# A change to a kernel

A Trainium2 kernel in raw Bass. Each change is traced through the code before it is run; then its result is given, and at the end why.

## The inputs

From the reference program:

~~~python
D_MODEL = 2048
BATCH = 1
SEQ = 256
DEPTH = 1
N_MIXERS = 2
N_HEADS = 16
HEAD_DIM = 128
N_KV_GROUPS = 4
HEADS_PER_GROUP = N_HEADS // N_KV_GROUPS
CMP_BLOCK = 32
CMP_STRIDE = 16
CMP_HIDDEN = 2 * HEAD_DIM
SEL_BLOCK = 64
SEL_TOPK = 16
WINDOW = 512
Q_BLOCK = 128
N_GATES = 3
KV_WIDTH = N_KV_GROUPS * HEAD_DIM
NSA_IN_COLS = N_HEADS * HEAD_DIM + 6 * KV_WIDTH + N_GATES * N_HEADS
REL_BUCKETS = 32
REL_MAX_DIST = 128
SSM_GROUP = 16
SSM_GROUPS = D_MODEL // SSM_GROUP
SSM_STATE = 64
D_FF = ((8 * D_MODEL + 2) // 3 + 255) // 256 * 256
N_NSA_LAYERS = (DEPTH + N_MIXERS - 1) // N_MIXERS
N_S5_LAYERS = DEPTH // N_MIXERS
RMS_EPS = 1e-6
NEG_INF = -1e30
FORCE_SCORE = 1e9
MIX_WIDTH = D_MODEL
BLOCK = 128
EPS = 1e-6
SWA_HEADS = 16
SWA_KV_HEADS = 2
SWA_HEAD_DIM = 64
SWA_GROUP = SWA_HEADS // SWA_KV_HEADS
WINDOW_2 = 128
MLA_HEADS = 8
MLA_Q_RANK = 384
MLA_KV_RANK = 128
MLA_NOPE_DIM = 128
MLA_ROPE_DIM = 64
MLA_V_DIM = 128
MLA_QK_DIM = MLA_NOPE_DIM + MLA_ROPE_DIM
def setup_inputs(seed=0):
    out = dict(first_inputs(seed))
    for name, value in second_inputs(seed + 1).items():
        if name != "x":
            out[name + "_2"] = value
    return out
def setup_inputs(seed=0):
    import zlib
    import numpy as np
    out = dict(_drawn_inputs(seed))
    spreads = {}
    factors = {'mix_norm_g': 7.388,
     'ffn_norm_g': 4.024,
     'final_norm_g': 2.806,
     'cmp_pos_k': 8.0,
     'b_mod_2': 3.729,
     'attn_norm_g_2': 8.0,
     'swa_sinks_2': 45.867,
     'rel_bias_2': 3.033,
     'mla_q_norm_g_2': 8.0,
     'mla_kv_norm_g_2': 8.0,
     'mlp_norm_g_2': 6.159,
     'final_norm_g_2': 7.775}
    for name, (base, spread) in spreads.items():
        noise = np.random.default_rng([zlib.crc32(name.encode()), seed]).standard_normal(out[name].shape)
        drawn = base * np.exp(spread * noise) if base else spread * noise
        out[name] = __import__('jax').numpy.asarray(drawn.astype(out[name].dtype))
    for name, factor in factors.items():
        out[name] = (out[name] * factor).astype(out[name].dtype)
    return out
~~~

## The kernel

This version passes the check below. Parts that the changes do not touch are left out, as marked.

~~~python
import math
from collections import deque
import numpy as np
import concourse.bass as bass
from concourse import mybir
F32 = mybir.dt.float32
F32R = mybir.dt.float32r
ALU = mybir.AluOpType
ACT = mybir.ActivationFunctionType
AX_X = mybir.AxisListType.X
S = 256
D = 2048
KT = D // 128
# ... lines 14 to 16 left out
EPS = 1e-6
NRAW = 4
KB = 1024
# ... lines 20 to 56 left out
CMP = [("c", 0, 0, 0, 256)]
class Plan:
    def __init__(self):
        self.slabs, self.chunks, self.parts, self.order = [], [], [], []
# ... lines 61 to 70 stand in the diff
    def queue(self, *together):
        for i in range(max(len(s["list"]) for s in together)):
            for s in together:
                if i < len(s["list"]):
                    n = len(self.chunks)
                    _, _, nk, last = s["list"][i]
                    self.chunks.append(s["list"][i])
# ... lines 78 to 91 left out
    def uses(self, unit, *banks):
        for b in banks:
            self.bank_turn[unit, b] = self.bank_count[b]
            self.bank_count[b] += 1
    def put(self, *unit):
        self.order.append(unit)
# ... lines 98 to 101 left out
def make_plan():
    P = Plan()
    slab, queue, put = P.slab, P.queue, P.put
    w = "nsa_w_in"
    nsa = {kind: [slab(kind, i, w, 0, KT, c + 256 * i, 256, WIDE, "h1") for i in range(2)]
           for kind, c in (("kc", 2048), ("vc", 2560), ("ks", 3072), ("kw", 4096))}
    nsa["vs"] = slab("vs", 0, w, 0, KT, 3584, 512, TOK512, "h1")
    nsa["gl"] = slab("gl", 0, w, 0, KT, 5040, 128, [("f", 0, 0, 0, S)], "h1")
# ... lines 110 to 116 stand in the diff
    first["list"] = [(first, k, n, k == 12) for k, n in ((0, 2), (2, 2), (4, 4), (8, 4), (12, 4))]
    second["list"] = [(second, k, 4, k == 12) for k in (0, 4, 8, 12)]
# ... lines 119 to 122 left out
    queue(nsa["vs"])
# ... lines 124 to 128 left out
    def down(kind, w, row0, kts, x, pair=False):
# ... lines 130 to 140 left out
    ffn1, P.down1_end = [], []
    for s0, n in ((0, 12), (12, 10)):
# ... lines 143 to 150 left out
        P.down1z_up = len(P.parts)
        ffn1.append((up, down("down1" if s0 == 0 else "down1z", "ffn_w_out", 2 * s0, 2 * n, "hid1")))
        for s in ffn1[-1][1]:
            s["hid0"] = s0
        P.down1_end.append(len(P.parts))
    ffn1_end = len(P.parts)
    W = "w_in_2"
    sl_qa = [slab("qa", i, W, 0, KT, 256 * i, 256, WIDE, "h4", per=4) for i in range(2)]
# ... lines 159 to 171 stand in the diff
           for j in range(4)]
    for s in uq + ukv:
        queue(s)
    out2 = down("out2", "w_out_2", 0, KT, "h5", True)
    out2_end = len(P.parts)
    ffn2, P.down2_end = [], []
# ... lines 178 to 190 left out
    P.chunk_at, P.laid = {}, {}
    for n, (s, k, nk, _) in enumerate(P.chunks):
        P.chunk_at[n] = P.laid.get(s["w"], 0)
        P.laid[s["w"]] = P.chunk_at[n] + 128 * nk * s["nc"]
    P.nsa_end, P.out1_end, P.ffn1_end, P.in2_end, P.out2_end = nsa_end, out1_end, ffn1_end, in2_end, out2_end
# ... lines 196 to 212 left out
    side, later, every = deque(), [], []
# ... lines 214 to 216 left out
    normed = {"h4": 0, "h6": 0}
    flushing = []
    gemvs = deque((p, j) for p in range(6) for j in range(16))
    def unit(*u):
        P.uses(u, *BANKS_OF.get(u[0], ()))
        if u[0] == "ssq":
# ... lines 223 to 229 stand in the diff
        if u[0] == "rowcast":
            have["row"] = u[1]
            if u[1] == 1:
                put("rowkeep", 1)
        if u == ("rstd", 0):
            have["rstd"] = True
# ... lines 236 to 302 left out
        elif x in ("h2", "h3", "h5"):
# ... lines 304 to 314 left out
        which = {"down1z": "h4", "out2": "h6", "down2z": None}[s["kind"]]
# ... lines 316 to 338 left out
        kind, m0 = s["kind"], s["arg"]
# ... lines 340 to 347 left out
        if kind in ("kc", "vc", "ks", "kw", "q"):
# ... lines 349 to 373 left out
    P.part_of = part_of
# ... lines 375 to 379 left out
        s, k, nk, last = P.chunks[n]
# ... lines 381 to 461 left out
    P.split_no, P.put_no = {}, {}
# ... lines 463 to 465 left out
    P.hl_free = hl_free
# ... lines 467 to 543 left out
    st["rate"] = 0.8
# ... lines 545 to 556 stand in the diff
    st["rate"] = 2
# ... lines 558 to 568 left out
    def wait_ge(self, sem, v):
        if v > self.seen.get(sem.num, 0):
            self.seen[sem.num] = v
            self.e.wait_ge(sem, v)
def build(nc, A, out):
    P = make_plan()
    ORDER, SLABS, CHUNKS, PARTS = P.order, P.slabs, P.chunks, P.parts
# ... lines 576 to 579 left out
    for n, (s, k, nk, last) in enumerate(CHUNKS):
        slab_end[s["i"]] = part_end[n]
    at = [BASE]
    def sem(name):
        return nc.alloc_semaphore(name)
    def sb(name, shape, dt=F32, offset=None):
        size = int(np.prod(shape[1:])) * 4
        if offset is None:
            offset = at[0]
            at[0] += (size + 31) // 32 * 32
        return nc.alloc_sbuf_tensor_at("m_" + name, shape, dt, offset=offset)
    ident = sb("ident", [128, 128])
    ones = sb("ones", [128, 128])
# ... lines 593 to 595 left out
    G2c = sb("G2c", [128, 16])
    gates = sb("gates", [128, 3, 16, 4])
    rstd = sb("rstd", [128, S])
    std = sb("std", [128, S])
    w2 = sb("w2", [128, 2, 2, 128])
    hidT = sb("hidT", [128, 2, 2, 60])
# ... lines 602 to 607 stand in the diff
    relb = sb("relb", [33, 16])
    stat = sb("stat", [128, 3, 6, 4])
    cst = sb("cst", [128, 4, 32])
    rstdc = sb("rstdc", [128, 2])
    stdc = sb("stdc", [128, 2])
    rstd2c = sb("rstd2c", [128, 2])
# ... lines 614 to 621 left out
    X = sb("X", [128, 2, D], offset=big_at)
# ... lines 623 to 627 left out
    acc_at = at[0]
# ... lines 629 to 631 left out
    def un(name, shape, kb, dt=F32):
        return sb(name, shape, dt, offset=U + int(kb * KB))
# ... lines 634 to 638 left out
    vs = un("vs", [128, 2, 512], 24)
    vw = un("vw", [128, 2, 512], 28)
# ... lines 641 to 648 left out
    ZHL = [un(f"ZHL{i}", [128, 32, 2, 60], 32 * i, F32R) for i in range(2)]
# ... lines 650 to 661 left out
    SR = [un(f"SR{i}", [128, S], 72 + i) for i in range(2)]
# ... lines 663 to 665 left out
    XG = un("XG", [128, 2, D], 0)
    XGT = un("XGT", [128, KT, S], 16)
    qaT = un("qaT", [128, 8, S], 0)
    Kpad = un("Kpad", [128, 2, 2, S], 8)
# ... lines 670 to 688 stand in the diff
    JUNK2 = sb("JUNK2", [128, 512], offset=acc_at + 6 * KB)
    JUNK3 = un("JUNK3", [128, 512], 20)
    GROW2 = sb("GROW2", [128, D], offset=acc_at)
    region = [nc.alloc_psum_tensor(f"region{i}", [128, 2, 512], F32) for i in range(2)]
    bank = {i: nc.alloc_psum_tensor(f"bank{i}", [128, 512], F32) for i in range(4, 8)}
    ss = bank[6][:, 0:S]
    gate_rows = [nc.dram_tensor(n, [D], F32, kind="Internal").ap() for n in ("gate_out2", "gate_down2")]
    toep = [nc.dram_tensor(n, [16, 384], F32, kind="Internal").ap() for n in ("toepA", "toepB")]
    cols, bmod, posT = consts[:, 0:100], consts[:, 100:196], consts[:, 196:260]
    g_mix, g_ffn, g_fin, g_att2, g_mlp2, g_fin2 = [cols[:, 16 * i:16 * i + 16] for i in range(6)]
    gq, gkv = cols[:, 96:99], cols[:, 99:100]
# ... lines 700 to 703 left out
    l_biasA, l_biasB, l_rope, l_out = sem("l_biasA"), sem("l_biasB"), sem("l_rope"), sem("l_out")
    l_xrows, l_crow = sem("l_xrows"), sem("l_crow")
    l_row = [sem(n) for n in ("l_row_final", "l_row_out2", "l_row_down2", "l_row_final2")]
    l_gate = [sem("l_gate_out2"), sem("l_gate_down2")]
    p_first = sem("p_first")
    p_part, p_ssq, p_toep, p_gates, p_cmpturn = [sem(n) for n in (
        "p_part", "p_ssq", "p_toep", "p_gates", "p_cmpturn")]
    p_kcc, p_vcc, p_cscore, p_cturn, p_scores, p_turn, p_values, p_vrows, p_latent, p_xturn, p_row = [sem(n) for n in (
        "p_kcc", "p_vcc", "p_cscore", "p_cturn", "p_scores", "p_turn", "p_values", "p_vrows", "p_latent", "p_xturn", "p_row")]
    b_out = {b: sem(f"b_out{b}") for b in range(4, 8)}
# ... lines 714 to 727 stand in the diff
    o_step, o_sr, o_zero = sem("o_step"), sem("o_sr"), sem("o_zero")
    free_sem = {0: r_out[0], 1: r_out[1], "x": v_x}
    def halves(s):
        return [region[s["reg"]][:, b, :] for b in range(2)]
    def left(s):
        return region[s["reg"]][:, :, 0:S]
    def right(s):
        return region[s["reg"]][:, :, S:2 * S]
    def by_token(t, n):
        a = t[:, :]
        return bass.AP(tensor=a.tensor, offset=a.offset, ap=[list(a.ap[0]), [0, n], [1, S]])
# ... lines 739 to 744 left out
    def two(b):
        return b[:, :].rearrange("p (m s) -> p m s", m=2)
    def name_slab(kind, arg=0):
        return next(s for s in SLABS if s["kind"] == kind and s["arg"] == arg)
    def freed(kind, arg=0):
        s = name_slab(kind, arg)
        return free_sem[s["free"][0]], s["free"][1]
    def ready(kind, arg=0):
# ... lines 753 to 756 left out
    def filled(unit, b):
        return P.bank_turn[unit, b] + 1
# ... lines 759 to 762 left out
    def tensor_program(e):
# ... lines 764 to 767 left out
        def bank_empty(unit, b):
            w.wait_ge(b_out[b], turn_no(unit, b))
        def tile_of(s, kx):
# ... lines 771 to 788 left out
            elif x in ("h4", "h6"):
                w.wait_ge(a_norm, kx + (1 if x == "h4" else 17))
                w.wait_ge(v_norm, kx + (1 if x == "h4" else 17))
                xh, xl = HI[:, kx, :], LO[:, kx, :]
            elif x in ("hid1", "hid2"):
# ... lines 794 to 799 left out
                else:
# ... lines 801 to 807 stand in the diff
            tiles = [tile_of(s, k + kk) for kk in range(a, z)]
# ... lines 809 to 812 left out
            for i, (xh, _) in enumerate(tiles):
                for _, c, b, off, width in s["groups"]:
                    stop = fin and turn == 1 and i == z - a - 1
                    if pairs:
                        mm = e.matmul(region[s["reg"]][:, b, :], hi[:, i, c:c + 128],
                                      both[:, k + a + i, :, :].rearrange("p a s -> p (a s)"), start=k + a + i == 0, stop=stop,
                                      skip_group_check=True)
                    else:
                        mm = e.matmul(region[s["reg"]][:, b, 0:S], lo[:, i, c:c + 128], xh, start=False, stop=stop,
                                      skip_group_check=True)
            if turn == 1:
                mm.then_inc(p_part, 1)
        def weights(n, kk, half=0):
            s, k, nk, last = CHUNKS[n]
# ... lines 827 to 846 left out
            for g, (kind, c, b, off, width) in enumerate(s["groups"]):
# ... lines 848 to 863 left out
                for i, (wv, xv) in enumerate(((wh, xh), (wh, xl), (wl, xh))):
# ... lines 865 to 871 left out
                    mm = e.matmul(o, lhs, rhs, start=start and i == 0, stop=fin and i == 2, skip_group_check=True)
# ... lines 873 to 877 left out
        def scores(i):
            w.wait_ge(b_out[4], turn_no(("scores", i), 4))
            w.wait_ge(b_out[5], turn_no(("scores", i), 5))
            if i < 16:
# ... lines 882 to 885 left out
                pairs = [lambda blk, n, kT=kT: [(qT[:, i, 128 * blk:128 * blk + 128], kT[:, g, 0:n])] for kT in (ksT, kwT)]
            elif i < 24:
# ... lines 888 to 902 stand in the diff
                    for j, (lhs, rhs) in enumerate(pr):
                        mm = e.matmul(bk[:, o:o + n], lhs, rhs, start=j == 0, stop=j == len(pr) - 1, skip_group_check=True)
            mm.then_inc(p_scores, 1)
# ... lines 906 to 913 left out
        def values(i):
# ... lines 915 to 918 left out
            mm = []
# ... lines 920 to 950 left out
        def rows_turned(which, m0, halves=(0, 1)):
# ... lines 952 to 963 left out
        for name, *arg in ORDER:
# ... lines 965 to 1020 left out
            elif name == "vcc":
                bank_empty(("vcc",), 5)
                for g in range(4):
                    for k in range(2):
                        mm = e.matmul(bank[5][0:15, 128 * g:128 * g + 128], hidT[:, 1, k, 15 * g:15 * g + 15], w2[:, 1, k, :],
                                      start=k == 0, stop=k == 1, skip_group_check=True)
                mm.then_inc(p_vcc, 1)
            elif name == "cscore":
# ... lines 1029 to 1032 left out
                for b in range(2):
                    for i in range(4):
                        n = 15 * (4 * b + i)
                        mm = e.matmul(bank[6][:, n:n + 15], qT[:, 4 * g + i, 128 * b:128 * b + 128], kccT[:, 15 * g:15 * g + 15],
                                      start=n == 0, stop=True, skip_group_check=True)
                mm.then_inc(p_cscore, 1)
            elif name == "cturn":
                g, = arg
                w.wait_ge(v_cp, g + 1)
                bank_empty(("cturn", g), 6)
                e.transpose(bank[6][:, 0:128], Pc[:, 0, :, :], ident[:, :])
                e.transpose(bank[6][:, 128:256], Pc[:, 1, :, :], ident[:, :]).then_inc(p_cturn, 1)
            elif name == "vrows":
                w.wait_ge(*freed("ka"))
                bank_empty(("vrows",), 5)
# ... lines 1048 to 1059 stand in the diff
            return v_gained, m0 // 2 + h + 1
        return v_x, name_slab("out1" if which == "h3" else "out2", m0)["x0"] + h + 1
    def product_no(x, m):
        return (m + 1 if m < 2 else m // 2 + 2) + (9 if x == "h6" else 0)
    def turned_no(which, m0):
        return {"h3": 0, "h4": 4, "h6": 8}[which] + m0 // 4 + 1
# ... lines 1066 to 1092 left out
        n = load_no[what, index]
        return RAW[n % NRAW], l_raw[n % NRAW], 16 * (n // NRAW + 1)
# ... lines 1095 to 1101 stand in the diff
        e.dma_start(consts[:, 0:16], A["columns"][:, 0:16]).then_inc(l_gain, 16)
        e.dma_start(consts[:, 16:260], A["columns"][:, 16:260]).then_inc(l_consts, 16)
        w.wait_ge(v_set, 1)
# ... lines 1105 to 1117 stand in the diff
                return
            w.wait_ge(p_part, slab_end[s["i"]])
            if kind in ("vs", "vw"):
                w.wait_ge(v_rstd, 1)
                dst = vs if kind == "vs" else vw
                if kind == "vs":
                    w.wait_ge(l_table[0], 16)
                e.activation(dst[:, 0, :], reg[0][:, :], ACT.Copy, scale=rstdc[:, 0:1])
                e.activation(dst[:, 1, :], reg[1][:, :], ACT.Copy, scale=rstdc[:, 1:2]).then_inc(out_sem, 1)
# ... lines 1127 to 1144 left out
            elif kind == "glu":
# ... lines 1146 to 1148 left out
                e.activation(quarter_of(HT, h), right(s), ACT.Copy).then_inc(a_right, 1)
            elif kind == "relu":
                h = s["hid"]
                w.wait_ge(p_values, 32)
# ... lines 1153 to 1181 stand in the diff
                i, = arg
                w.wait_ge(l_gain, 16)
                w.wait_ge(l_x[i], 16)
                for m in range(*XTILES[i]):
                    ins = e.activation(HI[:, m, :], xT[:, m, :], ACT.Copy, scale=g_mix[:, m:m + 1])
                ins.then_inc(a_h1, 1)
            elif name == "split":
                u, = arg
                n, a, z = PARTS[u]
                ncol = CHUNKS[n][0]["nc"]
# ... lines 1192 to 1204 left out
            elif name == "square":
# ... lines 1206 to 1209 left out
                e.activation(SQ[j % 2][:, :, :], xT[:, 4 * j:4 * j + 4, :], ACT.Square).then_inc(a_sq, 1)
# ... lines 1211 to 1213 left out
            elif name == "toep":
                w.wait_ge(p_toep, 1)
                e.activation(R16a[:, :], bank[5][0:16, 0:384], ACT.Copy).then_inc(b_out[5], 1)
                e.activation(R16b[:, :], bank[7][0:16, 0:384], ACT.Copy).then_inc(b_out[7], 1)
            elif name == "rstd":
                r, = arg
# ... lines 1220 to 1241 stand in the diff
                for b in range(2):
                    for br in range(3):
                        o = gates[:, br, :, b] if br == 0 else gates[:, 1, :, 2 * (1 - b) + br - 1]
                        src = bank[5][:, 128 * b + 80 + 16 * br:128 * b + 96 + 16 * br]
                        ins = e.activation(o, src, ACT.Sigmoid, scale=rstdc[:, b:b + 1])
# ... lines 1247 to 1253 stand in the diff
                        ins = e.activation(Vpad2[:, kv, par, :, 64 * par:64 * par + 64], src[:, :, 64 * kv:64 * kv + 64], ACT.Copy)
                ins.then_inc(b_out[5], 1)
            elif name == "zsplit":
                kv, = arg
                w.wait_ge(o_z, kv + 1)
                e.activation(ZHL[kv][:, :, 0, :], Z[:, :, :], ACT.Copy).then_inc(a_zhi, 1)
            elif name == "cmpend":
                kv, = arg
                w.wait_ge(p_part, slab_end[f"cmp{kv}"])
                e.activation(ZR[kv][0:120, :], bank[4][0:120, 0:256], ACT.Copy).then_inc(b_out[4], 1)
            elif name == "cmpturn":
                kv, = arg
                w.wait_ge(p_cmpturn, kv + 1)
                e.activation(hidT[:, kv, :, :], block_sums(1), ACT.Copy).then_inc(a_cright, 1)
            elif name == "gelu":
                kv, = arg
# ... lines 1270 to 1381 left out
            elif name == "final":
                m0, = arg
                w.wait_ge(v_rstd, 2)
                for h in range(2):
                    ins = e.activation(X[:, h, 128 * m0:128 * m0 + 512], XG[:, h, 128 * m0:128 * m0 + 512], ACT.Copy,
                                       scale=rstdc[:, h:h + 1])
                ins.then_inc(a_final, 1)
            elif name == "norm":
                x, m = arg
                w.wait_ge(v_ht, product_no(x, m))
                w.wait_ge(p_part, P.ffn1_end if x == "h4" else P.out2_end)
                sh = mod[:, m:m + 1] if x == "h4" else mod[:, 48 + m:49 + m]
                e.activation(HI[:, m, :], HT[m % 8 // 4][:, m % 4, :], ACT.Identity, bias=sh).then_inc(a_norm, 1)
            elif name == "warm":
                e.activation(spare[:, :], epsc[:, :], ACT.Sqrt)
            elif name == "stat4":
                h, = arg
                w.wait_ge(v_stat, 4 + h)
# ... lines 1400 to 1406 stand in the diff
                w.wait_ge(v_store, 3 * h + 2)
                e.dma_start(out_rows[:, h, 512:1024], YROW[:, h, 512:1024]).then_inc(l_out, 16)
    def vector_program(e):
        w = Waits(e)
# ... lines 1411 to 1416 stand in the diff
        def step(ins):
            ins.then_inc(v_step, 1)
# ... lines 1419 to 1435 stand in the diff
            if kind in ("out1", "down1", "down1z"):
                w.wait_ge(l_xrows, 16)
                w.wait_ge(a_sumsq, {"out1": 0, "down1": 8, "down1z": 8}[kind])
                w.wait_ge(p_xturn, {"out1": 0, "down1": 4, "down1z": 4}[kind])
                for h in hs:
                    e.tensor_tensor(X[:, h, c], reg[h][:, :], X[:, h, c], ALU.add).then_inc(v_x, 1)
            else:
# ... lines 1443 to 1446 left out
                else:
                    w.wait_ge(l_row[2], 16)
                    w.wait_ge(a_sumsq, 32)
                    w.wait_ge(p_xturn, 12)
                for h in hs:
                    e.tensor_tensor(GATED[:, h, :], reg[h][:, :], GROW[:, c], ALU.mult).then_inc(v_gmul, 1)
                for h in hs:
                    n_gated[0] += 1
                    w.wait_ge(v_gmul, n_gated[0])
# ... lines 1456 to 1462 stand in the diff
                w.wait_ge(a_right, s["wide"])
            if kind in ("kc", "vc", "ks", "kw", "q"):
                dst = feat_tiles(s)
                e.tensor_tensor(dst, left(s), dst, ALU.add).then_inc(out_sem, 1)
            elif kind == "qa":
                dst = feat_tiles(s)
                e.scalar_tensor_tensor(dst, left(s), 0.125, dst, ALU.mult, ALU.add).then_inc(out_sem, 1)
# ... lines 1470 to 1475 left out
                w.wait_ge(out_sem, s["free"][1])
                w.wait_ge(b_out[6], filled(("rowcast", 1), 6))
                e.tensor_tensor(sa, sa, by_token(rstd, 2), ALU.mult).then_inc(v_scaled, 1)
            elif kind == "glu":
# ... lines 1480 to 1482 left out
                w.wait_ge(out_sem, s["free"][1])
# ... lines 1484 to 1486 left out
                e.tensor_tensor(ht, ht, quarter_of(SA, h), ALU.mult).then_inc(v_hid, 1)
            elif kind == "relu":
                h = s["hid"]
                sa = quarter_of(SA, h)
                e.tensor_tensor(sa, left(s), sa, ALU.add).then_inc(out_sem, 1)
                w.wait_ge(out_sem, s["free"][1])
                w.wait_ge(a_hid, h - 3)
                w.wait_ge(v_hidlo, h - 3)
# ... lines 1495 to 1508 stand in the diff
                i, = arg
# ... lines 1510 to 1516 left out
            elif name == "split":
                u, = arg
                n, a, z = PARTS[u]
                ncol = CHUNKS[n][0]["nc"]
# ... lines 1521 to 1537 left out
            elif name == "feat":
                s = SLABS[arg[0]]
                dst = feat_tiles(s)
                w.wait_ge(r_out[s["reg"]], s["free"][1])
                w.wait_ge(v_rstd, 1)
                e.scalar_tensor_tensor(dst, dst, 128.0 ** -0.5 if s["kind"] == "q" else 1.0, by_token(rstd, 2), ALU.mult,
                                       ALU.mult).then_inc(v_feat, 1)
            elif name == "hid":
# ... lines 1546 to 1550 left out
                e.tensor_tensor(lo, quarter_of(HT, h), hi.bitcast(F32), ALU.subtract).then_inc(v_hidlo, 1)
            elif name == "rstd":
                r, = arg
                w.wait_ge(*sum_read(r))
# ... lines 1555 to 1572 stand in the diff
                raw, landing, value = raw_of("g", (p, j))
# ... lines 1574 to 1576 left out
                e.tensor_tensor_reduce(out=raw[:, :], in0=raw[:, :], in1=CROW[:, :], scale=1.0, scalar=bmod[:, c:c + 1],
                                       op0=ALU.mult, op1=ALU.add, accum_out=mod[:, c:c + 1]).then_inc(v_mod, 1)
            elif name == "zsplit":
                kv, = arg
                w.wait_ge(o_z, kv + 1)
                w.wait_ge(a_zhi, kv + 1)
                e.tensor_tensor(ZHL[kv][:, :, 1, :], Z[:, :, :], ZHL[kv][:, :, 0, :].bitcast(F32), ALU.subtract).then_inc(v_zlo, 1)
            elif name == "cmpturn":
                kv, = arg
# ... lines 1586 to 1636 left out
            elif name == "soft1":
# ... lines 1638 to 1644 left out
                else:
                    w.wait_ge(a_sumsq, 24)
                if i < 16:
                    w.wait_ge(l_biasA, 64)
                elif i < 24:
                    w.wait_ge(l_biasB, 16)
# ... lines 1651 to 1656 stand in the diff
                        table = biasA[:, i, :] if i < 16 else biasB[:, 2 * (i - 16) + br, :]
                        bias = from_right(table, 255, 256) if blk else from_right(table, 127, 128)
                    else:
# ... lines 1660 to 1666 stand in the diff
                w.wait_ge(b_out[4], filled(("scores", i), 4))
                some = slice(0, 4) if i < 24 else slice(0, 3, 2)
                e.tensor_scalar(stt[:, 1, some], stt[:, 0, some], -1.0, None, ALU.mult).then_inc(v_nm, 1)
                if 16 <= i < 24:
                    w.wait_ge(v_nm, i + 1)
                    e.tensor_tensor(stt[:, 4, :], stt[:, 1, :], SK[:, i - 16, :], ALU.add).then_inc(v_sk, 1)
# ... lines 1673 to 1776 left out
            elif name == "norm":
# ... lines 1778 to 1793 left out
                if n:
                    r = 2 if x == "h4" else 3
                    root = by_token(rstd, n)
                    if m < 2:
                        w.wait_ge(p_row, r)
                        root = bank[6][:, 0:S].rearrange("p (m s) -> p m s", m=1)
                    else:
                        w.wait_ge(b_out[6], filled(("rowcast", r), 6))
                    w.wait_ge(b_out[4 + first % 4 // 2], filled(("xturn", x, first // 4 * 4), 4 + first % 4 // 2))
                    if first >= 8:
                        w.wait_ge(a_norm, base + first - 6)
                        w.wait_ge(v_norm, base + first - 6)
                    e.tensor_tensor(HT[first % 8 // 4][:, first % 4:first % 4 + n, :], XGT[:, first:first + n, :], root,
                                    ALU.mult).then_inc(v_ht, 1)
                if m > 0 and m != 2:
                    low(m - 1)
                if m == KT - 1:
# ... lines 1811 to 1817 stand in the diff
                    e.tensor_scalar(y, y, rstdc[:, h:h + 1], None, ALU.mult).then_inc(v_store, 1)
    def gpsimd_program(e):
# ... lines 1820 to 1838 left out
        for name, *arg in ORDER:
# ... lines 1840 to 1881 left out
            elif name == "gate":
                p, = arg
                w.wait_ge(v_mod, 16 * p + 16)
                dst = gate_rows[p // 3]
# ... lines 1886 to 1901 left out
            elif name == "qrzero":
                w.wait_ge(v_ht, product_no("h4", 15))
                e.dma_start(cosT[:, :], A["c_cos"]).then_inc(l_rope, 16)
                e.dma_start(causal[:, :], A["c_causal"]).then_inc(l_rope, 16)
                e.dma_start(sinT[:, :], A["c_sin"]).then_inc(l_rope, 16)
# ... lines 1907 to 1916 stand in the diff
        w = Waits(e)
        for n, (what, index) in enumerate(P.loads):
# ... lines 1919 to 1929 left out
            if what == "w":
                s, k, nk, _ = CHUNKS[index]
                cells = nk * s["nc"]
                src, dst = chunk_of(A[s["w"]], P.chunk_at[index], cells), raw[:, 0:cells]
            else:
                p, j = index
                src, dst = A["w_mod_2"][16 * p + j], raw[:, :]
# ... lines 1937 to 1964 left out
def lay_out(inputs):
    arrays = {n: np.ascontiguousarray(inputs[n]) for n in IN_NAMES}
    P = make_plan()
    for name in P.laid:
        w = arrays[name][0]
# ... lines 1970 to 1976 stand in the diff
    arrays["x_rows"] = np.ascontiguousarray(arrays["x"][0].reshape(2, 128, D).transpose(1, 0, 2))
    arrays["x"] = np.ascontiguousarray(arrays["x"][0].T.reshape(KT, 128, S).transpose(1, 0, 2))
# ... lines 1979 to 1987 left out
def kernel(**inputs):
# ... lines 1989 to 1993 left out
    A = {}
    for name, a in arrays.items():
        A[name] = nc.dram_tensor(f"in_{name}", a.shape, F32, kind="ExternalInput").ap()
# ... lines 1997 to 2000 left out
~~~

## The check

Each version is built for the chip and then run in the instruction-level simulator with its race detector on. The run must end, and the outputs must be finite and agree with the reference within bounds. A version can fail by a data race, a semaphore race, a deadlock, NaN or inf, wrong values, a read of memory that it has not written, or a refusal by the build. The simulator fills memory that was never written with NaN and refuses most reads of bytes that still belong to an earlier tile.

## Change 1, to the kernel above

~~~diff
--- before.py
+++ after.py
@@ -61,10 +61,10 @@
         self.loads = []
         self.bank_turn = {}
         self.bank_count = {b: 0 for b in range(4, 8)}
-    def slab(self, kind, arg, w, row0, kts, c0, ncol, groups, x, per=None, base=0):
+    def slab(self, kind, arg, w, row0, kts, c0, ncol, groups, x, per=None, base=0, cols=None):
         per = per or max(1, min(8, 2048 // ncol))
         s = dict(tail={("down1z", 12): 1, ("out2", 12): 1, ("down2z", 12): 2}.get((kind, arg), 0), i=len(self.slabs), kind=kind, arg=arg, w=w, row0=row0, kts=kts, c0=c0, nc=ncol,
-                 groups=groups, x=x, base=base, reg=len(self.slabs) % 2)
+                 groups=groups, x=x, base=base, cols=cols or slice(c0, c0 + ncol), reg=len(self.slabs) % 2)
         s["list"] = [(s, k, min(per, kts - k), k + per >= kts) for k in range(0, kts, per)]
         self.slabs.append(s)
         return s
@@ -110,7 +110,7 @@
     nsa["vw"] = slab("vw", 0, w, 0, KT, 4608, 512, TOK512, "h1")
     nsa["q"] = [slab("q", i, w, 0, KT, 256 * i, 256, WIDE, "h1") for i in range(8)]
     cmps = [dict(i=f"cmp{kv}", kind="cmp", arg=kv, w=("cmp_w1_k", "cmp_w1_v")[kv], row0=0, kts=32, c0=0, nc=256,
-                 groups=CMP, x="z", tail=0) for kv in range(2)]
+                 groups=CMP, x="z", tail=0, cols=slice(0, 256)) for kv in range(2)]
     for s in cmps:
         s["list"] = [(s, k, 8, k == 24) for k in range(0, 32, 8)]
     first, second = nsa["kc"]
@@ -159,13 +159,19 @@
     sl_ka = slab("ka", 0, W, 0, KT, 1024, 256, [("f", 0, 0, 0, S), ("f", 128, 0, 256, S)], "h4")
     sl_qa += [slab("qa", i, W, 0, KT, 256 * i, 256, WIDE, "h4") for i in range(2, 4)]
     sl_cq = slab("cq", 0, W, 0, KT, 1280, 384, [("f", 0, 0, 0, S), ("f", 128, 0, 256, S), ("f", 256, 1, 0, S)], "h4", per=4)
-    sl_ckv = slab("ckv", 0, W, 0, KT, 1664, 192, [("f", 0, 0, 0, S), ("f", 64, 0, 256, S)], "h4")
+    sl_ckv = slab("ckv", 0, W, 0, KT, 1664, 256, [("f", 0, 0, 0, S), ("f", 128, 1, 0, S)], "h4",
+                  cols=[*range(1664, 1856), *range(1824, 1856), *range(1792, 1824)])
     queue(sl_qa[0], sl_qa[1])
     for s in (sl_ka, sl_qa[2], sl_qa[3], sl_cq, sl_ckv):
         queue(s)
     in2_end = len(P.parts)
-    uq = [slab("uq", j, "w_uq_2", 0, 3, 384 * j, 384,
-               [("f", 0, 0, 0, S), ("f", 192, 0, 256, S), ("f", 64, 1, 0, S), ("f", 256, 1, 256, S)], "cq", per=3)
+    def uq_columns(j):
+        nope = [192 * h + c for h in (2 * j, 2 * j + 1) for c in range(128)]
+        rope = [192 * h + 128 + c for h in (2 * j, 2 * j + 1) for c in range(64)]
+        return nope + rope + [c ^ 32 for c in rope]
+    uq = [slab("uq", j, "w_uq_2", 0, 3, 0, 512,
+               [("f", 0, 0, 0, S), ("f", 128, 0, 256, S), ("f", 256, 1, 0, S), ("f", 384, 1, 256, S)], "cq", per=3,
+               cols=uq_columns(j))
           for j in range(4)]
     ukv = [slab("ukv", j, "w_ukv_2", 0, 1, 512 * j, 512,
                 [("f", 0, 0, 0, S), ("f", 256, 0, 256, S), ("v0", 0, 1, 0, 256), ("v1", 0, 1, 256, 256)], "ckv", per=1)
@@ -223,7 +229,7 @@
             if u[1] == 0:
                 P.uses(("sum", 0), 6)
         elif u[0] == "latent":
-            P.uses(("sum", 3 + u[1]), 6)
+            P.uses(("sum", 3), 6)
         put(*u)
         if u[0] == "xturn" and u[1] == "h3":
             have["h3"] = u[2] + 4
@@ -545,12 +551,9 @@
     attention(16, 0, 8, False, "h5")
     run(*sl_qa[2:4])
     run(sl_cq)
-    put("latsq", 0)
-    later.append(("latent", 0))
     run(sl_ckv)
     flush("h5")
-    put("latsq", 1)
-    later.append(("latent", 1))
+    later.append(("latent",))
     run(*uq)
     drain()
     run(*ukv)
@@ -602,6 +605,9 @@
     kccT = sb("kccT", [128, 60])
     epsc = sb("epsc", [128, 1])
     eps2c = sb("eps2c", [128, 1])
+    eps192c = sb("eps192c", [128, 1])
+    stdl = sb("stdl", [128, 4])
+    rstdl = sb("rstdl", [128, 4])
     sinkr = sb("sinkr", [128, 16])
     SK = sb("SK", [128, 8, 4])
     rela = sb("rela", [33, 16])
@@ -670,19 +676,18 @@
     Vpad2 = un("Vpad2", [128, 2, 2, 2, 128], 12)
     CQH = un("CQH", [128, 4, S], 16, F32R)
     CQL = un("CQL", [128, 4, S], 20, F32R)
-    krp = un("krp", [128, S], 24)
     SP2 = [un(f"SP2_{i}", [128, 768], 64 + 3 * i) for i in range(3)]
     PT2 = [un("PT2_0", [128, 2, 384], 73), un("PT2_1", [128, 2, 384], 25)]
-    ropeX, ropeT, ropeU = [sb(n, [128, 2, S], offset=acc_at + 2 * KB * i) for i, n in enumerate(("ropeX", "ropeT", "ropeU"))]
+    ropeT, ropeU = [sb(n, [128, S], offset=acc_at + KB * i) for i, n in enumerate(("ropeT", "ropeU"))]
     vT2 = un("vT2", [128, S], 31)
     causal = un("causal", [128, S], 28)
     cosT = un("cosT", [128, S], 29)
     sinT = un("sinT", [128, S], 30)
     biasB = un("biasB", [128, 16, S], 32)
-    CQ = un("CQ", [128, 4, S], 48)
     CSQ = un("CSQ", [128, 4, S], 52)
     qnT = un("qnT", [128, 8, S], 48)
-    qrT = un("qrT", [128, 8, S], 56)
+    qrT = un("qrT", [128, 4, S], 56)
+    KRpad = un("KRpad", [128, 2, S], 60)
     knT = un("knT", [128, 8, S], 32)
     vb = un("vb", [128, 2, 1024], 40)
     YROW = un("YROW", [128, 2, D], 48)
@@ -714,14 +719,14 @@
     r_out = [sem("r_out0"), sem("r_out1")]
     a_h1, a_hi, a_right, a_cact, a_cexp, a_exp, a_hsplit, a_h3, a_silu, a_hid = [sem(n) for n in (
         "a_h1", "a_hi", "a_right", "a_cact", "a_cexp", "a_exp", "a_hsplit", "a_h3", "a_silu", "a_hid")]
-    a_std, a_norm, a_sumsq, a_final, a_latsq, a_lathi, a_rope, a_kv, a_q, a_put, a_store = [sem(n) for n in (
-        "a_std", "a_norm", "a_sumsq", "a_final", "a_latsq", "a_lathi", "a_rope", "a_kv", "a_q", "a_put", "a_store")]
+    a_std, a_norm, a_sumsq, a_final, a_lat, a_vb, a_q, a_put, a_store = [sem(n) for n in (
+        "a_std", "a_norm", "a_sumsq", "a_final", "a_lat", "a_vb", "a_q", "a_put", "a_store")]
     v_set, v_h1, v_feat, v_scaled, v_lo, v_x, v_mod, v_rstd, v_vzero, v_pc0, v_cmp, v_cp = [sem(n) for n in (
         "v_set", "v_h1", "v_feat", "v_scaled", "v_lo", "v_x", "v_mod", "v_rstd", "v_vzero", "v_pc0", "v_cmp", "v_cp")]
     v_nm, v_sk, v_step, v_p, v_hsplit, v_h3, v_hid, v_hidlo, v_ht, v_norm, v_gained, v_stat, v_spread = [sem(n) for n in (
         "v_nm", "v_sk", "v_step", "v_p", "v_hsplit", "v_h3", "v_hid", "v_hidlo", "v_ht", "v_norm", "v_gained", "v_stat", "v_spread")]
-    v_gates, v_sinks, v_lat, v_latlo, v_rope, v_ropeout, v_gmul, v_yg, v_store = [sem(n) for n in (
-        "v_gates", "v_sinks", "v_lat", "v_latlo", "v_rope", "v_ropeout", "v_gmul", "v_yg", "v_store")]
+    v_gates, v_sinks, v_latlo, v_rope, v_gmul, v_yg, v_store = [sem(n) for n in (
+        "v_gates", "v_sinks", "v_latlo", "v_rope", "v_gmul", "v_yg", "v_store")]
     a_zhi, a_cright, a_gelu, v_zlo = [sem(n) for n in ("a_zhi", "a_cright", "a_gelu", "v_zlo")]
     o_z = sem("o_z")
     a_sq = sem("a_sq")
@@ -801,7 +806,10 @@
                     xh, xl = HXH[:, kx - 16, :], HXL[:, kx - 16, :]
             else:
                 m = kx if x == "cq" else 3
-                w.wait_ge(v_latlo, 1 if x == "cq" else 2)
+                if x == "cq":
+                    w.wait_ge(*freed("cq"))
+                else:
+                    w.wait_ge(v_latlo, 1)
                 xh, xl = CQH[:, m, :], CQL[:, m, :]
             return xh, xl
         def half_of_part(s, u, a, z, k, turn, fin):
@@ -888,15 +896,14 @@
                 h = i - 16
                 w.wait_ge(*freed("qa", h // 2))
                 w.wait_ge(*freed("ka"))
-                w.wait_ge(o_zero, 3)
+                w.wait_ge(o_zero, 2)
                 pairs = [lambda blk, n, par=par: [(qaT[:, h, 128 * blk:128 * blk + 128], Kpad[:, h // 4, par, 0:n])] for par in range(2)]
             else:
                 h = i - 24
-                w.wait_ge(o_zero, 4)
                 w.wait_ge(v_rope, 2 + h // 2)
                 w.wait_ge(*freed("ukv", h // 2))
                 pairs = [lambda blk, n: [(qnT[:, h, 128 * blk:128 * blk + 128], knT[:, h, 0:n]),
-                                         (qrT[:, h, 128 * blk:128 * blk + 128], krp[:, 0:n])]]
+                                         (qrT[:, h // 2, 128 * blk:128 * blk + 128], KRpad[:, h % 2, 0:n])]]
             for br, pair in enumerate(pairs):
                 for blk, bk, o, n in ((0, bank[4], 128 * br, 128), (1, bank[5], 256 * br, 256)):
                     pr = pair(blk, n)
@@ -1048,12 +1055,14 @@
                 e.transpose(bank[5][:, 0:128], vT2[:, 0:128], ident[:, :])
                 e.transpose(bank[5][:, 128:256], vT2[:, 128:256], ident[:, :]).then_inc(p_vrows, 1)
             elif name == "latent":
-                i, = arg
-                ms = ((0, 1, 2), (3,))[i]
-                w.wait_ge(a_latsq, i + 1)
-                bank_empty(("sum", 3 + i), 6)
-                for j, m in enumerate(ms):
-                    mm = e.matmul(ss, ones[:, :], CSQ[:, m, :], start=j == 0, stop=j == len(ms) - 1, skip_group_check=True)
+                w.wait_ge(a_lat, 3)
+                bank_empty(("sum", 3), 6)
+                e.matmul(ss, ones[:, :], CSQ[:, 3, :], start=True, stop=True, skip_group_check=True)
+                for c, ms in ((S, (0, 1, 2)), (S + 2, (3,))):
+                    for h in range(2):
+                        for m in ms:
+                            mm = e.matmul(bank[6][:, c + h:c + h + 1], CSQ[:, m, 128 * h:128 * h + 128], ones[:, 0:1],
+                                          start=False, stop=m == ms[-1], skip_group_check=True)
                 mm.then_inc(p_latent, 1)
     def quarter(which, m0, h):
         if which == "h4":
@@ -1095,7 +1104,6 @@
     load_no = {x: n for n, x in enumerate(P.loads)}
     def sum_read(r):
         return b_out[6], filled(("sum", r), 6)
-    roots = {("rstd", 0): 1, ("latent", 0): 3, ("latent", 1): 4}
     out_rows = out[0].rearrange("(t p) d -> p t d", p=128)
     def scalar_program(e):
         w = Waits(e)
@@ -1105,13 +1113,6 @@
         e.activation(spare[:, :], ones[:, 0:1], ACT.Square)
         def root(dst, src, n):
             return e.activation(dst, src, ACT.Sqrt, bias=epsc[:, 0:1], scale=1.0 / n)
-        def rope_swap(c, src, n):
-            w.wait_ge(v_rope, c)
-            for q in (2, 3):
-                p = q ^ 1
-                ins = e.activation(ropeX[32 * q:32 * q + 32, 0:n, :],
-                                   src[32 * p:32 * p + 32, :].rearrange("p (h s) -> p h s", h=n), ACT.Copy)
-            ins.then_inc(a_rope, 1)
         def evac(s):
             kind, reg, out_sem = s["kind"], halves(s), r_out[s["reg"]]
             if kind[:3] in ("out", "dow"):
@@ -1153,29 +1154,33 @@
                 w.wait_ge(v_hid, h - 3)
                 e.activation(quarter_of(SA, h), right(s), ACT.Copy).then_inc(a_right, 1)
             elif kind == "ka":
-                w.wait_ge(o_zero, 3)
+                w.wait_ge(o_zero, 2)
                 for kv in range(2):
                     for par in range(2):
                         e.activation(Kpad[64 * par:64 * par + 64, kv, par, :], reg[0][64 * kv:64 * kv + 64, 0:S], ACT.Copy)
                 e.activation(vT2[:, :], reg[0][:, S:2 * S], ACT.Copy).then_inc(out_sem, 1)
             elif kind == "cq":
-                e.activation(CQ[:, 0, :], reg[0][:, 0:S], ACT.Copy)
-                e.activation(CQ[:, 1, :], reg[0][:, S:2 * S], ACT.Copy)
-                e.activation(CQ[:, 2, :], reg[1][:, 0:S], ACT.Copy).then_inc(out_sem, 1)
+                for m in range(2):
+                    e.activation(CQH[:, m, :], reg[0][:, S * m:S * m + S], ACT.Copy, scale=gq[:, m:m + 1])
+                e.activation(CSQ[:, 0:2, :], two(reg[0]), ACT.Square).then_inc(a_lat, 1)
+                e.activation(CQH[:, 2, :], reg[1][:, 0:S], ACT.Copy, scale=gq[:, 2:3])
+                e.activation(CSQ[:, 2, :], reg[1][:, 0:S], ACT.Square).then_inc(a_lat, 1)
             elif kind == "ckv":
-                e.activation(CQ[:, 3, :], reg[0][:, 0:S], ACT.Copy).then_inc(a_kv, 1)
-                rope_swap(0, reg[0][:, S:2 * S], 1)
+                e.activation(CQH[:, 3, :], reg[0][:, 0:S], ACT.Copy, scale=gkv[:, 0:1])
+                e.activation(CSQ[:, 3, :], reg[0][:, 0:S], ACT.Square).then_inc(a_lat, 1)
             elif kind == "uq":
                 j = s["arg"]
-                w.wait_ge(v_latlo, 2)
+                if j >= 2:
+                    w.wait_ge(p_latent, 1)
                 e.activation(qnT[:, 2 * j:2 * j + 2, :], two(reg[0]), ACT.Copy).then_inc(a_q, 1)
-                rope_swap(1 + j, reg[1][:, :], 2)
             elif kind == "ukv":
                 j = s["arg"]
                 w.wait_ge(b_out[4], filled(("scores", 23), 4))
-                e.activation(knT[:, 2 * j:2 * j + 2, :], two(reg[0]), ACT.Copy)
-                e.activation(vb[:, :, 256 * j:256 * j + 256], reg[1][:, :].rearrange("p (t c) -> p t c", t=2),
-                             ACT.Copy).then_inc(out_sem, 1)
+                w.wait_ge(v_rstd, 3)
+                for t in range(2):
+                    ins = e.activation(vb[:, t, 256 * j:256 * j + 256], reg[1][:, 256 * t:256 * t + 256], ACT.Copy,
+                                       scale=rstdl[:, 2 + t:3 + t])
+                ins.then_inc(a_vb, 1)
         for u in ORDER:
             name, *arg = u
             if name == "h1":
@@ -1220,22 +1225,12 @@
                 w.wait_ge(p_ssq, 4)
                 root(std[:, :], ss, D)
                 root(stdc[:, :], bank[6][:, S:S + 2], D).then_inc(b_out[6], 1)
-            elif name == "latsq":
-                i, = arg
-                a, b = ((0, 3), (3, 4))[i]
-                if i == 0:
-                    w.wait_ge(*freed("cq"))
-                else:
-                    w.wait_ge(a_kv, 1)
-                e.activation(CSQ[:, a:b, :], CQ[:, a:b, :], ACT.Square).then_inc(a_latsq, 1)
             elif name == "latent":
-                i, = arg
-                a, b = ((0, 3), (3, 4))[i]
-                w.wait_ge(p_latent, i + 1)
-                w.wait_ge(v_rstd, roots[u] - 1)
-                root(std[:, :], ss, (384, 128)[i]).then_inc(b_out[6], 1)
-                w.wait_ge(v_lat, i + 1)
-                e.activation(CQH[:, a:b, :], CQ[:, a:b, :], ACT.Copy).then_inc(a_lathi, 1)
+                w.wait_ge(p_latent, 1)
+                w.wait_ge(v_rstd, 2)
+                root(std[:, :], ss, 128)
+                e.activation(stdl[:, 0:2], bank[6][:, S:S + 2], ACT.Sqrt, bias=eps192c[:, 0:1], scale=192.0 / 384)
+                root(stdl[:, 2:4], bank[6][:, S + 2:S + 4], 128).then_inc(b_out[6], 1)
             elif name == "gates":
                 w.wait_ge(p_gates, 1)
                 w.wait_ge(v_rstd, 1)
@@ -1247,7 +1242,7 @@
                 ins.then_inc(b_out[5], 1)
             elif name == "vrows":
                 w.wait_ge(p_vrows, 1)
-                w.wait_ge(o_zero, 3)
+                w.wait_ge(o_zero, 2)
                 src = bank[5][:, 0:256].rearrange("p (h c) -> p h c", h=2)
                 for kv in range(2):
                     for par in range(2):
@@ -1400,7 +1395,7 @@
                 root(stdc[:, h:h + 1], total[:, 0, h:h + 1], D).then_inc(a_std, 1)
             elif name == "store":
                 h, = arg
-                w.wait_ge(v_rstd, 5 + h)
+                w.wait_ge(v_rstd, 4 + h)
                 y = YROW[:, h, 1536:2048]
                 w.wait_ge(v_yg, 7 + h)
                 e.activation(y, y, ACT.Copy, scale=rstdc[:, h:h + 1]).then_inc(a_store, 1)
@@ -1411,6 +1406,7 @@
         e.memset(ones[:, :], 1.0).then_inc(v_set, 1)
         e.memset(eps2c[:, :], EPS * EPS).then_inc(v_set, 1)
         e.memset(epsc[:, :], EPS).then_inc(v_set, 1)
+        e.memset(eps192c[:, :], 192 * EPS)
         e.memset(rela[32:33, :], NEG).then_inc(v_set, 1)
         e.memset(relb[32:33, :], NEG).then_inc(v_set, 1)
         n_step, n_gated = [0], [0]
@@ -1419,17 +1415,6 @@
             n_step[0] += 1
         def stepped():
             w.wait_ge(v_step, n_step[0])
-        def rope_rest(c, src, n, dst, out_sem):
-            w.wait_ge(a_rope, c + 1)
-            w.wait_ge(l_rope, 48)
-            for h in range(n):
-                ins = e.tensor_tensor(ropeT[64:128, h, :], src[64:128, S * h:S * h + S], cosT[64:128, :], ALU.mult)
-                if h == n - 1:
-                    ins.then_inc(out_sem, 1)
-                ins = e.tensor_tensor(ropeU[64:128, h, :], ropeX[64:128, h, :], sinT[64:128, :], ALU.mult)
-            ins.then_inc(v_ropeout, 1)
-            w.wait_ge(v_ropeout, c + 1)
-            e.tensor_tensor(dst, ropeT[64:128, 0:n, :], ropeU[64:128, 0:n, :], ALU.add).then_inc(v_rope, 1)
         def add_rows(s, hs):
             kind, reg = s["kind"], halves(s)
             c = slice(128 * s["arg"], 128 * s["arg"] + 512)
@@ -1456,7 +1441,7 @@
                     e.tensor_tensor(X[:, h, c], GATED[:, h, :], X[:, h, c], ALU.add).then_inc(v_x, 1)
         def evac(s):
             kind, reg, out_sem = s["kind"], halves(s), r_out[s["reg"]]
-            if kind in ("vs", "vw", "gl", "ka", "cq", "ukv"):
+            if kind in ("vs", "vw", "gl", "ka"):
                 return
             w.wait_ge(p_part, slab_end[s["i"]])
             if s["groups"] is WIDE:
@@ -1495,14 +1480,40 @@
                 w.wait_ge(a_norm, 32)
                 w.wait_ge(v_norm, 32)
                 e.scalar_tensor_tensor(quarter_of(HT, h), sa, 0.0, sa, ALU.max, ALU.mult).then_inc(v_hid, 1)
+            elif kind == "cq":
+                for m in range(3):
+                    w.wait_ge(a_lat, m // 2 + 1)
+                    ins = e.scalar_tensor_tensor(CQL[:, m, :], reg[m // 2][:, S * (m % 2):S * (m % 2) + S], gq[:, m:m + 1],
+                                                 CQH[:, m, :].bitcast(F32), ALU.mult, ALU.subtract)
+                ins.then_inc(out_sem, 1)
+            elif kind == "ukv":
+                j = s["arg"]
+                w.wait_ge(b_out[4], filled(("scores", 23), 4))
+                w.wait_ge(v_rstd, 3)
+                w.wait_ge(a_vb, j + 1)
+                e.tensor_tensor(knT[:, 2 * j:2 * j + 2, :], two(reg[0]), by_token(rstd, 2), ALU.mult).then_inc(out_sem, 1)
             elif kind == "ckv":
+                w.wait_ge(a_lat, 3)
+                e.scalar_tensor_tensor(CQL[:, 3, :], reg[0][:, 0:S], gkv[:, 0:1], CQH[:, 3, :].bitcast(F32),
+                                       ALU.mult, ALU.subtract).then_inc(v_latlo, 1)
+                w.wait_ge(l_rope, 48)
                 w.wait_ge(o_zero, 3)
-                rope_rest(0, reg[0][:, S:2 * S], 1, krp[64:128, :].rearrange("p (h s) -> p h s", h=1), out_sem)
+                e.tensor_tensor(ropeT[0:64, :], reg[1][0:64, 0:S], cosT[0:64, :], ALU.mult)
+                e.tensor_tensor(ropeU[0:64, :], reg[1][64:128, 0:S], sinT[64:128, :], ALU.mult).then_inc(out_sem, 1)
+                w.wait_ge(out_sem, s["free"][1])
+                e.tensor_tensor(KRpad[0:64, 0, :], ropeT[0:64, :], ropeU[0:64, :], ALU.add)
+                e.tensor_tensor(KRpad[64:128, 1, :], ropeT[0:64, :], ropeU[0:64, :], ALU.add).then_inc(v_rope, 1)
             elif kind == "uq":
                 j = s["arg"]
-                w.wait_ge(o_zero, 4)
+                w.wait_ge(l_rope, 48)
+                w.wait_ge(a_norm, 16)
+                w.wait_ge(v_norm, 16)
+                w.wait_ge(v_rope, j + 1)
+                e.tensor_tensor(ropeT[:, :], reg[1][:, 0:S], cosT[:, :], ALU.mult)
                 w.wait_ge(a_q, j + 1)
-                rope_rest(1 + j, reg[1][:, :], 2, qrT[64:128, 2 * j:2 * j + 2, :], out_sem)
+                e.tensor_tensor(ropeU[:, :], reg[1][:, S:2 * S], sinT[:, :], ALU.mult).then_inc(out_sem, 1)
+                w.wait_ge(out_sem, s["free"][1])
+                e.tensor_tensor(qrT[:, j, :], ropeT[:, :], ropeU[:, :], ALU.add).then_inc(v_rope, 1)
         for u in ORDER:
             name, *arg = u
             if name == "h1":
@@ -1555,18 +1566,9 @@
                 e.reciprocal(rstdc[:, :], stdc[:, :])
                 e.reciprocal(rstd[:, :], std[:, :]).then_inc(v_rstd, 1)
             elif name == "latent":
-                i, = arg
-                ms, gcols = (((0, 1, 2), gq), ((3,), gkv))[i]
-                w.wait_ge(*sum_read(3 + i))
+                w.wait_ge(*sum_read(3))
+                e.reciprocal(rstdl[:, :], stdl[:, :])
                 e.reciprocal(rstd[:, :], std[:, :]).then_inc(v_rstd, 1)
-                w.wait_ge(v_rstd, roots[u])
-                for j, m in enumerate(ms):
-                    ins = e.scalar_tensor_tensor(CQ[:, m, :], CQ[:, m, :], gcols[:, j:j + 1], rstd[:, :], ALU.mult, ALU.mult)
-                ins.then_inc(v_lat, 1)
-                a, b = ms[0], ms[-1] + 1
-                w.wait_ge(v_lat, i + 1)
-                w.wait_ge(a_lathi, i + 1)
-                e.tensor_tensor(CQL[:, a:b, :], CQ[:, a:b, :], CQH[:, a:b, :].bitcast(F32), ALU.subtract).then_inc(v_latlo, 1)
             elif name == "gemv":
                 p, j = arg
                 c = 16 * p + j
@@ -1651,6 +1653,7 @@
                     w.wait_ge(v_sinks, 1)
                 else:
                     w.wait_ge(l_rope, 48)
+                    w.wait_ge(v_rstd, 3)
                 for j, o, n, br, blk in softmax_parts(i):
                     src = bank[5][:, 256 * br:256 * br + 256] if blk else bank[4][:, 128 * br:128 * br + 128]
                     if i < 24:
@@ -1660,7 +1663,7 @@
                         bias = causal[:, :] if blk else causal[:, 128:256]
                     ins = e.tensor_tensor_reduce(
                         out=sp[:, o:o + n], in0=src, in1=bias,
-                        scale=1.0 if i < 24 else 192.0 ** -0.5, scalar=SK[:, i - 16, j:j + 1] if 16 <= i < 24 else -3.0e38,
+                        scale=1.0 if i < 24 else rstdl[:, blk:blk + 1], scalar=SK[:, i - 16, j:j + 1] if 16 <= i < 24 else -3.0e38,
                         op0=ALU.add, op1=ALU.max, accum_out=stt[:, 0, j:j + 1])
                     if br == (1 if i < 24 else 0):
                         ins.then_inc(b_out[5 if blk else 4], 1)
@@ -1811,7 +1814,7 @@
                     low(m)
             elif name == "store":
                 h, = arg
-                w.wait_ge(v_rstd, 5 + h)
+                w.wait_ge(v_rstd, 4 + h)
                 for m0 in (0, 4, 8):
                     y = YROW[:, h, 128 * m0:128 * m0 + 512]
                     w.wait_ge(v_yg, m0 // 2 + h + 1)
@@ -1907,10 +1910,9 @@
                 w.wait_ge(a_final, 4)
                 e.memset(Kpad[:, :, :, :], 0.0).then_inc(o_zero, 1)
                 e.memset(Vpad2[:, :, :, :, :], 0.0).then_inc(o_zero, 1)
-                e.memset(krp[0:64, :], 0.0).then_inc(o_zero, 1)
                 w.wait_ge(a_norm, 16)
                 w.wait_ge(v_norm, 16)
-                e.memset(qrT[0:64, :, :], 0.0).then_inc(o_zero, 1)
+                e.memset(KRpad[:, :, :], 0.0).then_inc(o_zero, 1)
     def chunk_of(t, first, cells):
         return bass.AP(tensor=t.tensor, offset=t.offset + first, ap=[[cells, 128], [1, cells]])
     def sync_program(e):
@@ -1970,7 +1972,7 @@
         flat = np.empty(P.laid[name], np.float32)
         for n, (s, k, nk, _) in enumerate(P.chunks):
             if s["w"] == name:
-                rows = w[(s["row0"] + k) * 128:(s["row0"] + k + nk) * 128, s["c0"]:s["c0"] + s["nc"]]
+                rows = w[(s["row0"] + k) * 128:(s["row0"] + k + nk) * 128, s["cols"]]
                 at = P.chunk_at[n]
                 flat[at:at + rows.size].reshape(128, nk, s["nc"])[:] = rows.reshape(nk, 128, s["nc"]).transpose(1, 0, 2)
         arrays[name] = flat
~~~

### Trace

1. Hunks in order.
   - `slab` gains `cols`; the cmp dicts get `cols=slice(0, 256)`.
   - ckv is 256 columns wide and uses bank 1. uq is 512 wide with permuted columns.
   - `latent` becomes one unit using `("sum", 3)` on bank 6; `latsq` goes.
   - Three small tiles are added. `krp`, `CQ`, `ropeX` go; `KRpad` is at 60 KB and `qrT` is halved.
   - Semaphores `a_lat` and `a_vb` are new. `o_zero` and `v_rstd` counts fall by one.
   - Evacuations of cq, ckv, uq, ukv are rewritten. MLA scores take `scale=rstdl[:, blk:blk + 1]`. `lay_out` reads `s["cols"]`.

2. Do the columns match the groups? For ckv, `[*range(1664, 1856), *range(1824, 1856), *range(1792, 1824)]` gives 192 + 32 + 32 = 256. Columns 128..191 of the slab are rope and 192..255 are the half-swapped rope, so bank 1 holds rope in rows 0..63 and swapped rope in rows 64..127. For uq, c = 192h + 128 + r, and 192h + 128 is a multiple of 64, so `c ^ 32` flips bit 5 of r. This is the same swap as the removed `rope_swap`. Counts are 256 + 128 + 128 = 512, and groups start at 0, 128, 256, 384. One chunk has 3 * 512 = 1536 cells; gemv lines show RAW used with `raw[:, :]` beside D-wide rows. The rule that cuts chunks into parts is left out.

3. `rows` in `lay_out`: a row slice with a column list gives [128*nk, nc], and `P.laid` counts `128 * nk * s["nc"]`, so sizes agree. The cmp dicts bypass `slab` but carry `cols`. No KeyError arises from the printed dicts.

4. cq evacuation. Scalar writes CQH 0 and 1, then the Square over bank 0 makes `a_lat` 1; CQH 2 and CSQ 2 make it 2. Vector waits `m // 2 + 1`: 1, 1, 2 for m = 0, 1, 2. Can both engines touch one bank together? Vector reads bank 0 after scalar's last bank-0 instruction and bank 1 after its last there. `out_sem` rises once, by vector, after both, matching the single scalar increment it replaces. The PE's uq read waits `freed("cq")`, which orders CQH through `a_lat` and CQL directly.

5. Who held CQH/CQL (16..24 KB) before? XGT covers 16..32 KB. The cq matmuls wait `a_norm` and `v_norm` up to 16, and those follow the vector reads of XGT, so scalar's write behind `p_part` is ordered. CSQ at 52..56 KB was written just after cq before as well. qnT for j = 2 and 3 lands on 52..56, and `if j >= 2: w.wait_ge(p_latent, 1)` holds it until the PE has read CSQ. For j = 0 and 1 it is 48..52, where CQ no longer exists.

6. ckv evacuation. Scalar reads only bank 0, ending with `a_lat` 3; vector waits 3, writes CQL 3 and gives `v_latlo` 1, the value the PE needs for ukv. It then reads bank 1 alone. `ropeU[0:64]` comes from `reg[1][64:128]` and `sinT[64:128]`: one PSUM input, one SBUF. The adds take two SBUF inputs starting at partition 0, in the same quadrant. KRpad was zeroed by gpsimd's third `o_zero`, and vector waits 3. The PE's first KRpad read waits `v_rope` 2, after ckv's 1.

7. uq evacuation. For j = 0, vector waits `v_rope` 1, for j = 3 it waits 4, so `ropeT` is rewritten only after its last add. Vector reads bank 1 while scalar reads bank 0; `out_sem` follows `a_q` j + 1. The removed `o_zero` 4 wait had covered the norm waits for 56..64 KB; `a_norm` 16 and `v_norm` 16 now stand in vector's code. Scores for h wait `2 + h // 2`: 2 for heads 0 and 1, 5 for heads 6 and 7. Total `v_rope` is 5.

8. Are cosT and sinT rows 0..63 meaningful? Only 64..127 were read before. The DMA fills all 128 rows from `A["c_cos"]`, so nothing is unwritten; the lines building the table are left out. It must repeat per 64 rows for uq. The full-height load is consistent with that, but this stays a small risk.

9. `latent` on bank 6. The first matmul has start=True over columns 0..255. The Trainium skill (PSUM page) says this clears the whole bank's bits on the written quadrants, so columns 256..259 with start=False overwrite at first and then accumulate. Columns 256 and 257 sum m = 0, 1, 2; 258 and 259 take m = 3. The PE is waiting on `a_lat` 3, so all CSQ is present. Scalar releases the bank once, on its third Sqrt.

10. Arithmetic: `stdl[:, 0:2]` = sqrt(sum * 192/384 + 192 eps) = sqrt(192) times the cq rms, whose reciprocal is rstd times 192^-0.5. Query tokens are on partitions, block = `blk`, so `rstdl[:, blk:blk + 1]` fits. knT is scaled by `by_token(rstd, 2)`, vb by columns 2 + t; the rope key is correctly unscaled. The causal mask stays hugely negative under a positive scale.

11. Is a [P, 1] `scale` legal in `tensor_tensor_reduce`? Passing code gives an AP to `scalar` only. The Trainium skill (DVE scalar operands) allows per-partition pointer scalars, two if they share a dtype; here the other is an immediate. The builder's acceptance is not printed.

12. Counts. `v_rstd`: latent is now 3, stores wait 4 + h instead of 5 + h. Scalar waits 2 before overwriting `std`. `eps192c` carries no increment, but it precedes `v_rstd` 2 in vector's queue. `gq` and `gkv` are now read by scalar; scalar has by then followed vector's modulation work that used the same constants load, though that wait is in lines left out.

13. Is a deadlock possible in the order? Before, scalar's uq 0 evacuation waited `v_latlo` 2, so the second latent had to stand ahead of it; the same `later.append` is now needed only before uq 2, and `drain()` precedes ukv. The old `latsq` 1 after `flush` needed ckv's evacuation already placed, so `a_lat` 3 is reachable.

14. ukv: vector reads bank 0 after `a_vb` j + 1, scalar bank 1, and vector alone frees the region. The biasB area is protected by `scores` 23 on both engines. The new SBUF tiles are three 32-byte slots.

15. Nothing printed leads to a failure. The riskiest new access is the pointer `scale` in the MLA score reduction, ordered by `w.wait_ge(v_rstd, 3)`; next are the table rows 0..63. The forecast is a pass, with residual doubt on the build and on values.

Verdict before the run: it passes the check (chance of passing: 77 in 100).

### Result

The version passed the check. It also gave the right result on a Trainium2 chip.

## Why change 1 passed

A near version failed with a data race:

~~~text
RaceCondition: Single-core race (core 0)
WRITE(m_ropeT_148) without proper synchronization with prior op READ(m_ropeT_148) which is DVE instruction #1369, but this WRITE is only synchronized with DVE instructions through #1367.
Prior Instruction I-19018 : DVE TensorTensor out=[dt.float32@m_KRpad_158_set+33024:[[512, 64], [1, 256]]] in=[dt.float32@m_ropeT_148_set:[[256, 64], [1, 256]], dt.float32@m_ropeU_149_set:[[256, 64], [1, 256]]] op=AluOpType.add  update:S[v_rope]++1
[cut]
~~~

From that version to this one:

~~~diff
--- before.py
+++ after.py
@@ -1509,4 +1509,5 @@
                 w.wait_ge(a_norm, 16)
                 w.wait_ge(v_norm, 16)
+                w.wait_ge(v_rope, j + 1)
                 e.tensor_tensor(ropeT[:, :], reg[1][:, 0:S], cosT[:, :], ALU.mult)
                 w.wait_ge(a_q, j + 1)
~~~

The easiest break was scratch reuse. `ropeT` and `ropeU` are now one `[128, S]` tile each, used by ckv and then by all four uq slabs. Vector reads them in the final adds and overwrites them in the next slab.

The removed `rope_swap` waited `v_rope` c before raising `a_rope`, and `rope_rest` waited `a_rope` c + 1, so with c = 1 + j the earlier adds were covered. That chain is gone. `w.wait_ge(v_rope, j + 1)` replaces it with the same count: 1 for uq 0, after ckv, and 4 for uq 3.

The near version lacks only that line. The prior read in its message, I-19018 (DVE #1369), is ckv's second KRpad add: output offset 33024 = 64 * 512 + 256, 64 partitions, update `v_rope`. The write is likely uq 0's `ropeT` multiply. Its synchronisation reached only #1367, likely the `ropeU` multiply that raised `out_sem`; the two adds follow it.

The deciding rule comes from the message: the checker requires proper synchronization, here a semaphore wait, between a read and a later overwrite even when both are on the Vector engine. The near version on a chip: not run.

The trace in hindsight. The forecast was right. Step 7 decided it: `ropeT` is rewritten only after its last add, with waits of 1 for j = 0 and 4 for j = 3; the total of 5 recounts as 1 + 4. It did not mention the removed transitive chain through `a_rope`. 

The passing runs settle step 11's doubt about the pointer `scale`, step 8's about rows 0..63 of the tables, and step 13's about placement, for this version. Steps 2, 8, 12 and 13 leaned on left-out lines: the part rule, the table contents, scalar's ordering behind the constants load, and the schedule.

To carry over. When a change removes a cross-engine handshake around reused scratch, check that a wait or an explicit drain still orders the next overwrite after the last read, even when both are on the Vector engine.
